# A change to a kernel

A Trainium2 kernel in raw Bass. Each change is traced through the code before it is run; then its result is given, and at the end why.

## The inputs

From the reference program:

~~~python
D_MODEL = 2048
BATCH = 1
SEQ = 512
DEPTH = 1
CTX_LEN = 256
GRID_W = 64
S5_WIDTH = 1024
S5_GROUP = 16
S5_GROUPS = S5_WIDTH // S5_GROUP
S5_STATE = 64
HY_WIDTH = 1024
HY_BANDS = 16
HY_POS_DIM = 1 + 2 * HY_BANDS
HY_HIDDEN = 64
HY_DECAY_TARGET = 1e-2
HY_FAST_PCT = 0.3
HY_SLOW_PCT = 1.5
SHORT_CONV = 3
D_FF = -(-8 * D_MODEL // (3 * 256)) * 256
IN_COLS = S5_WIDTH + 3 * HY_WIDTH + 2 * D_MODEL
N_ADA = 6
EPS = 1e-6
DT_MIN = 1e-3
DT_MAX = 1e-1
kernel_name = "hybrid_s5_hyena_prefix_dit_block"
~~~

The reference program's inputs, by name, type and shape:

~~~text
x: float32 [1, 512, 2048]
c: float32 [1, 2048]
ctx: float32 [1, 256, 2048]
c_ctx: float32 [2048]
w_ada: float32 [1, 2048, 12288]
b_ada: float32 [1, 12288]
norm_mix: float32 [1, 2048]
w_in: float32 [1, 2048, 8192]
s5_a_re: float32 [1, 2, 64, 64]
s5_a_im: float32 [1, 2, 64, 64]
s5_log_dt: float32 [1, 2, 64]
s5_b_re: float32 [1, 2, 64, 64, 16]
s5_b_im: float32 [1, 2, 64, 64, 16]
s5_c_re: float32 [1, 2, 64, 16, 64]
s5_c_im: float32 [1, 2, 64, 16, 64]
s5_d: float32 [1, 1024]
w_glu: float32 [1, 1024, 4096]
hy_conv_w: float32 [1, 3, 3072]
hy_conv_b: float32 [1, 3072]
hy_f1_w: float32 [1, 33, 64]
hy_f1_b: float32 [1, 64]
hy_f1_freq: float32 [1, 64]
hy_f2_w: float32 [1, 64, 64]
hy_f2_b: float32 [1, 64]
hy_f2_freq: float32 [1, 64]
hy_f3_w: float32 [1, 64, 2048]
hy_decay: float32 [1, 2, 1024]
hy_bias: float32 [1, 1024]
w_hy_out: float32 [1, 1024, 2048]
w_out: float32 [1, 2048, 2048]
norm_ffn: float32 [1, 2048]
w_ffn_in: float32 [1, 2048, 11264]
w_ffn_out: float32 [1, 5632, 2048]
norm_f: float32 [2048]
~~~

## The kernel

This version passes the check below. Parts that the changes do not touch are left out, as marked.

~~~python
import math
import numpy as np
import concourse.bass as bass
from concourse import mybir
P = 128
D = 2048
SEQ = 512
CTX = 256
GRID = 64
S5W = 1024
HYW = 1024
STATE = 64
# ... lines 13 to 18 left out
KT = D // P
# ... lines 20 to 85 left out
MUL, ADD, SUB = ALU.mult, ALU.add, ALU.subtract
# ... lines 87 to 102 left out
def block_kernel(nc, vecs_d, w_ac_d, w_ar_d, w_in_d, w_glu_d, w_hy_d, w_out_d, w_fi_d, w_fo_d, x_d, ctx_d,
                 s5a_d, s5b_d, s5c_d, filt_d, f3w_d, decay_d, postab_d,
# ... lines 105 to 130 left out
    ada = [at(f"ada_mix{j}", (24, 174, 190)[j], [P, KT, 2, P]) for j in range(3)]
# ... lines 132 to 215 left out
    postab2 = at("postab2", 57.5, [P, 8, 8 + GRID])
# ... lines 217 to 260 left out
    s_pos = sem("postab_loaded")
# ... lines 262 to 395 left out
    with nc.Block() as block:
        @block.sync
        def _(sp):
            def x_in(g):
                sp.dma_start(x_raw[:, 4 * g:4 * g + 4, :], x_d[:, 4 * g:4 * g + 4, :]).then_inc(s_x[g], 16)
            def ada_mix(c):
                if c >= 3:
                    sp.wait_ge(am_used, c - 2)
                sp.dma_start(ada[c % 3][:, :, :, :].rearrange("p j s m -> p (j s m)"), w_ac_d[c]).then_inc(am_in[c % 3], 16)
# ... lines 405 to 415 left out
            for c in range(3):
                ada_mix(c)
            tab_in(1)
            sp.dma_start(ident[:, :], ident_d).then_inc(s_id, 16)
            ada_mix(3)
            ada_mix(4)
# ... lines 422 to 425 left out
            for c in range(5, 11):
                ada_mix(c)
            sp.wait_ge(s_squ, 2 * KT)
            weights(0)
            ada_mix(11)
            weights(2)
            ada_mix(12)
            ada_mix(13)
            sp.wait_ge(kf_free, 8)
            weights(1)
            for c in range(14, KT):
                ada_mix(c)
# ... lines 438 to 505 left out
        def _(pool):
            pool.memset(ones[:, :], 1.0).then_inc(s_cmod, 1)
            pool.dma_start(postab[:, :, :], postab_d).then_inc(s_pos, 16)
# ... lines 509 to 577 left out
                pool.dma_start(l_d[t], Lst[t % 2][:, :]).then_inc(l_out, 16)
                if t + 2 < NS:
                    c_slot(t + 2)
                pool.wait_ge(l_out, 16 * (t + 1))
                if t >= 2:
                    pool.wait_ge(y_ps, t - 1)
                for g in range(4):
                    lags = bass.AP(tensor=l_d.tensor, offset=(P * t + 32 * g) * 15 * GROUP,
                                   ap=[[GROUP, CH], [15 * GROUP, GROUP], [1, P]])
                    pool.dma_start(TL[t % 2][:, g, :], lags).then_inc(t_in[t % 2], 16)
            def store_y(half, i0, i1):
                pool.wait_ge(y_ev, NS // 2 * (half + 1))
                for i in range(i0, i1):
                    pool.dma_start(y_v[32 * half:32 * half + 32, :, i, :].rearrange("g h c -> h g c"),
                                   U8[GROUP * i:GROUP * i + GROUP, 32 * half:32 * half + 32, NC_CTX:]).then_inc(y_out, 16)
            pool.wait_ge(rec_dn, 1)
            pool.wait_ge(sr_mv, 16)
            for c in range(2):
                silu_row(silu_g[c][:, :], 512 * c, 512)
            for r in range(3):
                ada_in(r)
            for r in gate_rows(P3):
                ada_in(r + 3)
            for t in range(NS):
                toeplitz(t)
                for r in gate_rows(P3 + 1 + t):
                    if r + 3 < N_GATE:
                        ada_in(r + 3)
                if 10 <= t < 14:
                    store_y(0, 2 * (t - 10), 2 * (t - 9))
            pool.wait_ge(y_ps, NS)
            pool.wait_ge(uh_out, 16 * ST)
            pool.wait_ge(x0_out, 16 * ST)
            def filter_spectrum(n):
                q, p = n // 2, n % 2
                if n >= 2:
                    pool.wait_ge(yv, n - 1)
                for e in range(2):
                    pool.dma_start(kfr[p][:, e, :, :], kf_d[2 * e + p, :, :, CW * q:CW * q + CW].rearrange("s p c -> p s c")
                                   ).then_inc(k_in[p], 16)
            store_y(1, 0, CH)
            pool.wait_ge(ada1_used, N_GATE)
            for s in range(2):
                pool.dma_start(tf_raw[:, s, :, :], tabs_d[s].rearrange("p (t k) -> p t k", t=4)).then_inc(tf_in[s], 16)
            pool.dma_start(uh[:, 0:4, :], uh_d[0:4].rearrange("c p t -> p c t")).then_inc(uh_in[0], 16)
            pool.wait_ge(y_out, 256)
            for c in range(4):
                pool.dma_start(y_st[c][:, :, :, :], y_d[2 * P * c:2 * P * c + 2 * P].rearrange("(c p) j i -> p c j i", p=P)
                               ).then_inc(y_in[c // 2], 16)
            for n in range(2):
                filter_spectrum(n)
            pool.dma_start(uh[:, 4:8, :], uh_d[4:8].rearrange("c p t -> p c t")).then_inc(uh_in[1], 16)
            for half in range(2):
                pool.dma_start(x0z[:, 4 * half:4 * half + 4, :],
                               x0_d[4 * half:4 * half + 4].rearrange("c p t -> p c t")).then_inc(x0_in[half], 16)
            pool.wait_ge(w_used, N_IN)
            for s in range(2):
                pool.dma_start(tg_raw[:, s, :, :, :].rearrange("p f e t -> p (f e t)"), tabs_d[2 + s]).then_inc(tg_in[s], 16)
            for n in range(2, 8):
                filter_spectrum(n)
            pool.wait_ge(pq_ps, 8)
            for r in range(N_GATE, 68):
                if N_GATE + 2 <= r < N_GATE + 4:
                    pool.wait_ge(yv, 5 + r - N_GATE)
                if r == N_GATE + 3:
                    silu_row(silu_m[:, 1024:2048], 1024, 1024)
                if r == 60:
                    pool.wait_ge(sr_mv, 64)
                    silu_row(silu_m[:, 0:1024], 0, 1024)
                ada_in(r)
            pool.wait_ge(w_used, H_OUT)
            pool.dma_start(postab2[:, :, :], postab_d).then_inc(s_pos, 16)
            def store_x(g):
                pool.wait_ge(o_free, 4 * g + 4)
                pool.dma_start(xs_d[:, 4 * g:4 * g + 4, :], xacc[:, 4 * g:4 * g + 4, :]).then_inc(xs_out, 16)
            for g in range(4):
                pool.dma_start(xacc[:, 4 * g:4 * g + 4, :], x_d[:, 4 * g:4 * g + 4, :]).then_inc(xa_in[g], 16)
                for r in range((68, 72, 80, 88)[g], (72, 80, 88, N_WIDE)[g]):
                    ada_in(r)
                if g:
                    store_x(g - 1)
            store_x(3)
            for r in range(N_WIDE, N_WIDE + 2):
                ada_in(r)
            def store_act(g):
                pool.wait_ge(ft_rd, g + 1)
                pool.dma_start(act_d[:, g, :], f_s[:, :]).then_inc(act_st[g % 2], 16)
            def pair_product(p):
                pool.wait_ge(fa_free, N_PLAIN + 6 * p + 6)
                pool.wait_ge(wz_free, 2 * p + 2)
                pool.tensor_tensor(f_s[:, :], f_s[:, :], u_sum[:, :], MUL).then_inc(ft_rd, 1)
            def load_act(c, part):
                k0, nk = CHUNKS[c][0:2]
                a, b = 4 * part, min(4 * part + 4, nk)
                pool.dma_start(a_raw[:, a:b, :], act_d[:, k0 + a:k0 + b, :]).then_inc(act_in[part], 16)
            def load_blocks(c):
                k0 = CHUNKS[c][0]
                for j, k, h, s in ((0, 0, 0, 0), (3, 0, 1, 0), (6, K_S, 1, 1), (1, K_S, 0, 2)):
                    pool.dma_start(b_raw[j][:, :, :], act_d[:, k0 + k:k0 + k + K_S, CW * h:CW * h + CW]).then_inc(act_in[s], 16)
            def stored(count):
                for b in range(2):
                    pool.wait_ge(act_st[b], 16 * count)
            for g in range(TILES - 1):
                if g == TILES - 2:
                    stored(7)
                    pool.wait_ge(w_used, N_D - 6)
                    load_act(0, 0)
                if g >= N_PLAIN:
                    pair_product(g - N_PLAIN)
                store_act(g)
                if 2 <= g < 32:
                    ada_in(N_WIDE + g)
            pool.wait_ge(w_used, N_D - 3)
            load_act(0, 1)
            pool.wait_ge(w_used, N_D)
            for half in range(2):
                for h in range(2):
                    pool.dma_start(xout[:, h, 8 * half:8 * half + 8, :],
                                   xs_d[:, 8 * half:8 * half + 8, CW * h:CW * h + CW]).then_inc(xs_in[half], 16)
            pair_product(N_PAIR - 1)
            store_act(TILES - 1)
            stored(23)
            for c in (1, 3):
                pool.wait_ge(w_used, N_D + D_FIRST[c - 1])
                load_blocks(c)
                pool.wait_ge(w_used, N_D + D_FIRST[c])
                for part in range(2):
                    load_act(c + 1, part)
            for h in range(2):
                pool.wait_ge(q_rs, 3 + h + 1)
                for k in range(N_POOL):
                    if h == 0:
                        pool.wait_ge(q_norm, KT + k + 1)
                    pool.tensor_tensor(xout[:, h, k, :], xout[:, h, k, :], rs_out[:, h, :], MUL).then_inc(q_rd, 1)
        @block.scalar
        def _(act):
            def split_hi(n):
                act.wait_ge(w_ld[slot(n)], 16 * loads[n])
                act.activation(hw_hi[slot(n)][:, :], hw_raw[slot(n)][:, :], ACT.Copy).then_inc(w_hi, 1)
            act.wait_ge(s_vec, 16)
            act.activation(silu_c[:, :, 0], vecs[:, V_C:V_C + KT], ACT.Silu)
            act.activation(silu_c[:, :, 1], vecs[:, V_CC:V_CC + KT], ACT.Silu).then_inc(s_silu, 1)
            act.activation(silu_k[:, :], vecs[:, V_C:V_C + KT], ACT.Silu).then_inc(s_silu, 1)
            def filter_sin(layer):
                act.wait_ge(s_h1a, layer + 1)
                if layer == 0:
                    ins = act.activation(fh[2][:, :], fh[0][:, :], ACT.Sin)
                else:
                    for r in range(2):
                        for s in range(2):
                            ins = act.activation(fh[3][HID * r:HID * r + HID, CW * s:CW * s + CW],
                                                 fh[0][HID * s:HID * s + HID, :], ACT.Sin)
                ins.then_inc(s_h1, 1)
            def square(k):
                if k >= 4:
                    act.wait_ge(s_squ, k - 3)
                if k >= KT:
                    act.wait_ge(s_xp, k - KT + 1)
                    act.activation(sqr[k % 4][:, :], x_raw[:, k - KT, :], ACT.Square).then_inc(s_sq, 1)
                else:
                    if k == 0:
                        act.wait_ge(s_ctx, 16)
                    act.activation(sqr[k % 4][:, 0:CTX], c_raw[:, k, :], ACT.Square).then_inc(s_sq, 1)
            def windows(t):
                if t >= 2:
                    act.wait_ge(s_tap, t - 1)
                for c in range(4):
                    act.activation(win[t % 2][c][:, :], decay[:, 512 * c:512 * c + 512], ACT.Exp,
                                   scale=vecs[:, V_NEGT + t:V_NEGT + t + 1]).then_inc(s_win, 1)
            def ada_rows(c):
                act.wait_ge(am_used, c + 1)
                act.activation(arow[c % 2][:, :], ps[6 + c % 2][:, 0:2 * P], ACT.Copy).then_inc(am_row, 1)
            def h_hi_tile(k):
                act.wait_ge(s_hv, k + 1)
                act.activation(h_hi[:, k, :], x_raw[:, k, :], ACT.Identity, bias=md[:, k, 0:1]).then_inc(s_hh, 1)
            def hc_hi_tile(k):
                act.wait_ge(cv_, k + 1)
                act.activation(hc_hi[:, k, :], c_raw[:, k, :], ACT.Identity, bias=md[:, k, 1:2]).then_inc(ch_, 1)
            filter_sin(0)
            act.wait_ge(s_dec, 32)
            act.activation(decay[:, :], decay[:, :], ACT.Abs).then_inc(s_absd, 1)
            act.wait_ge(s_absd, 1)
            filter_sin(1)
            windows(0)
            windows(1)
            ada_rows(0)
            ada_rows(1)
            windows(2)
            ada_rows(2)
            windows(3)
            ada_rows(3)
            for k in range(KT):
                square(k)
            ada_rows(4)
            for st in range(8):
                if 1 <= st < 5:
                    for k in range(KT + 4 * st - 4, KT + 4 * st):
                        square(k)
                if st == 4:
                    act.wait_ge(s_squ, 2 * KT)
                    act.activation(ssr[:, 0:SEQ], ps[4][:, :], ACT.Copy)
                    act.activation(ssr[:, SEQ:SEQ + CTX], ps[5][:, 0:CTX], ACT.Copy).then_inc(s_row, 1)
                if 2 <= st < 7:
                    ada_rows(3 + st)
                if st == 5:
                    act.wait_ge(s_var, 1)
                    act.activation(rt6[:, 2, :], rt6[:, 1, :], ACT.Sqrt).then_inc(s_sqrt, 1)
                if st == 6:
                    act.wait_ge(s_rsp, 1)
                    act.activation(rs_x[:, :], ps[5][:, :], ACT.Copy).then_inc(s_rs, 1)
                    act.activation(rs_c[:, :], ps[4][:, 0:CTX], ACT.Copy).then_inc(s_rs, 1)
                if st == 7:
                    h_hi_tile(0)
                    hc_hi_tile(0)
                    split_hi(0)
                    ada_rows(10)
                    ada_rows(11)
            for k in range(KT):
                if k < KT - 1:
                    h_hi_tile(k + 1)
                    hc_hi_tile(k + 1)
                if k == 0:
                    act.wait_ge(kf_free, 8)
                if k < 2:
                    split_hi(k + 1)
                if k < 4:
                    ada_rows(12 + k)
                if k >= 3 and k % 2 == 1:
                    split_hi(k // 2 + 2)
            def x_bank(u):
                return ps[u if u < U_K else (6, 0, 1, 2)[u - U_K]]
            def c_bank(u):
                return ps[4 + u // 2][:, CTX * (u % 2):CTX * (u % 2) + CTX] if u < U_K else ps[(7, 4, 5, 3)[u - U_K]][:, 0:CTX]
            def store_u(u):
                b = u % 2
                act.wait_ge(w_used, max(2 * u + 2, 2 * U_K))
                if u >= 2:
                    act.wait_ge(u_out[b], 16 * (u // 2))
                act.activation(u_st[b][:, :, NC_CTX:], x_bank(u)[:, :].rearrange("p (c j) -> p j c", j=CH), ACT.Copy)
                act.activation(u_st[b][:, :, 0:NC_CTX], c_bank(u).rearrange("p (c j) -> p j c", j=CH),
                               ACT.Copy).then_inc(u_fa, 1)
                act.wait_ge(u_fa, u + 1)
                act.dma_start(u_d[P * u:P * u + P], u_st[b][:, :, :]).then_inc(u_out[b], 16)
            act.wait_ge(s_par, 16)
            act.activation(lt[:, 0, :], s5a[:, 2, :], ACT.Exp).then_inc(lam_s, 1)
            def power_rows():
                for ri in range(2):
                    act.wait_ge(p_tr, ri + 1)
                    rows = ps[6 + ri][:, :].rearrange("p (k s) -> p k s", k=CH)
                    act.activation(p_st[0:64, ri, :, :], rows[0:64], ACT.Copy)
                    act.activation(p_st[64:128, ri, :, :], rows[64:128, ::-1, :], ACT.Copy).then_inc(p_cp, 1)
                act.wait_ge(p_cp, 2)
                for d in range(2):
                    for ri in range(2):
                        act.dma_start(p_d[:, ri, d].rearrange("a q s -> q a s"), p_st[64 * d:64 * d + 64, ri, :, :]).then_inc(p_out, 16)
            for u in range(U_K, U_H):
                for e in range(U_K if u == U_K else 1):
                    store_u(e if u == U_K else u - 1)
                if u == U_H - 1:
                    power_rows()
                split_hi(2 * u + 2)
                if u == U_K:
                    act.wait_ge(lam_z, 1)
                    act.activation(lt[:, 3, :], lt[:, 1, :], ACT.Exp).then_inc(lam_s, 1)
                    act.wait_ge(lam_z, 2)
                    act.activation(lt[:, 7, :], lt[:, 5, :], ACT.Sin)
                    act.activation(lt[:, 8, :], lt[:, 6, :], ACT.Sin).then_inc(lam_s, 1)
                split_hi(2 * u + 3)
            def chunk_inputs(t):
                act.wait_ge(xs_ps, 2 * t + 2)
                for a in range(2):
                    for ri in range(2):
                        for d in range(2):
                            src = ps[2 + d][64 * ri:64 * ri + 64, 0:4 * NCH].rearrange("p (q a c) -> p a c q", a=2, c=NCH)[:, a]
                            dst = X[64 * a:64 * a + 64, :, ri, NPAIR * d + 2 * t:NPAIR * d + 2 * t + 2]
                            if d == 0:
                                act.activation(dst, src, ACT.Copy)
                            else:
                                act.activation(dst[:, 0:NC_CTX, :], src[:, NC_CTX - 1::-1, :], ACT.Copy)
                                ins = act.activation(dst[:, NC_CTX:NCH, :], src[:, NCH - 1:NC_CTX - 1:-1, :], ACT.Copy)
                ins.then_inc(xs_ev, 1)
            for v in range(24):
                u = U_H + v
                if v == 0:
                    store_u(U_H - 1)
                if 2 <= v < 18:
                    chunk_inputs(v - 2)
                split_hi(2 * u + 2)
                split_hi(2 * u + 3)
            def gate_tile(g):
                b = g % 2
                act.wait_ge(w_used, 2 * (U_G + g) + 2)
                if g >= 2:
                    act.wait_ge(g_st[b], 16 * (g // 2))
                act.activation(gst[b][:, :], ps[b][:, :], ACT.Sigmoid).then_inc(g_free, 1)
                act.wait_ge(g_free, g + 1)
                act.dma_start(gates_d[g], gst[b][:, :]).then_inc(g_st[b], 16)
            def out_states(t):
                if t == 0:
# ... lines 877 to 1160 left out
        def _(dve):
# ... lines 1162 to 1188 left out
            def position(k):
                if k % 4 == 0:
                    dve.wait_ge(s_x[k // 4], 16)
                add_position(x_raw, postab, k).then_inc(s_xp, 1)
            def taps(t):
                w = win[t % 2]
                dve.wait_ge(f3_ps, 2 * t + 2)
                dve.wait_ge(s_win, 4 * t + 4)
                for c in range(4):
                    ins = tt(w[c][:, :], ps[c][:, :], w[c][:, :], MUL)
                ins.then_inc(f3_free, 1)
                dve.wait_ge(f3_free, t + 1)
                if t == 0:
                    for c in range(2, 4):
                        dve.memset(w[c][0:1, :], 0.0)
                    for c in range(2):
                        ins = tt(w[c][0:1, :], w[c][0:1, :], hyb[0:1, 512 * c:512 * c + 512], ADD)
                    link(ins)
                for half in range(2):
                    tt(taps_s[:, t, 512 * half:512 * half + 512], w[half][:, :], w[2 + half][:, :], ADD)
                    ins = tt(taps_d[:, t, 512 * half:512 * half + 512], w[half][:, :], w[2 + half][:, :], SUB)
                ins.then_inc(s_tap, 1)
            for j in range(4):
                ins = dve.memset(ps[4 + j][:, :], 0.0)
            ins.then_inc(s_pz, 1)
            dve.wait_ge(s_filt, 16)
            for layer in range(2):
                filter_argument(layer)
            dve.wait_ge(s_pos, 16)
            def mix_coefficients(c):
                dve.wait_ge(am_cmb, c + 1)
                ins = tt(md[:, c, :], ps[6 + c % 2][:, 2 * P:2 * P + 4], vecs[:, V_B4 + 4 * c:V_B4 + 4 * c + 4], ADD)
                link(ins)
                ts(mu[:, c, :], md[:, c, 2:4], 1.0, vecs[:, V_NM + c:V_NM + c + 1], ADD, MUL).then_inc(c_mod, 1)
                dve.wait_ge(c_mod, c + 1)
            def h_scaled(k):
                stt(x_raw[:, k, :], x_raw[:, k, :], mu[:, k, 0:1], rs_x[:, :], MUL, MUL).then_inc(s_hv, 1)
            def h_lo_tile(k):
                dve.wait_ge(s_hh, k + 1)
                stt(h_lo[:, k, :], x_raw[:, k, :], md[:, k, 0:1], h_hi[:, k, :].bitcast(F32), ADD, SUB).then_inc(s_hl, 1)
            def hc_scaled(k):
                if k == 0:
                    dve.wait_ge(s_squ, KT)
                stt(c_raw[:, k, :], c_raw[:, k, :], mu[:, k, 1:2], rs_c[:, :], MUL, MUL).then_inc(cv_, 1)
            def hc_lo_tile(k):
                dve.wait_ge(ch_, k + 1)
                stt(hc_lo[:, k, :], c_raw[:, k, :], md[:, k, 1:2], hc_hi[:, k, :].bitcast(F32), ADD, SUB).then_inc(cl_, 1)
            def block(k):
                h_scaled(k)
                hc_scaled(k)
                h_lo_tile(k)
                hc_lo_tile(k)
            def filter_fold(st):
                b = st % 2
                dve.wait_ge(kf_ps, st + 1)
                if st >= 2:
                    dve.wait_ge(kf_out[b], 16 * (st // 2))
                even, odd = ps[2 * b][:, :], kf_odd[b][:, :]
                link(dve.tensor_copy(odd, ps[2 * b + 1][:, :]))
                tt(kfs[b][:, 0, :], even, odd, ADD)
                tt(kfs[b][:, 1, :], even, odd, SUB).then_inc(kf_free, 1)
            taps(0)
            mix_coefficients(0)
            mix_coefficients(1)
            taps(1)
            taps(2)
            mix_coefficients(2)
            taps(3)
            mix_coefficients(3)
            for j in range(4):
                position(j)
            mix_coefficients(4)
            a, b, c, e, r = (rt6[:, j, :] for j in range(5))
            for st in range(8):
                if 1 <= st < 4:
                    for k in range(4 * st, 4 * st + 4):
                        position(k)
                if st == 5:
                    dve.wait_ge(s_ss, 1)
                    link(ts(a, ps[4][:, 0:6], 1.0 / D, EPS, MUL, ADD))
                    dve.reciprocal(b, a).then_inc(s_var, 1)
                if st == 7:
                    dve.wait_ge(s_rs, 2)
                    block(0)
                    split_lo(0)
                filter_fold(st)
                if st >= 3:
                    mix_coefficients(2 + st)
                if st == 5:
                    dve.wait_ge(s_sqrt, 1)
                    link(tt(e, c, c, MUL))
                    link(tt(e, e, a, MUL))
                    link(ts(e, e, -0.5, 1.5, MUL, ADD))
                    link(tt(r, e, c, MUL))
                    dve.wait_ge(s_id, 16)
                    for j in range(6):
                        ts(dg[:, j, :], ident[:, :], rt6[:, 4, j:j + 1], None, MUL).then_inc(s_dg, 1)
            mix_coefficients(10)
            for k in range(KT):
                if k < KT - 1:
                    block(k + 1)
                if k == 0:
                    mix_coefficients(11)
                if 2 <= k < 6:
                    mix_coefficients(10 + k)
                if k < 2:
                    split_lo(k + 1)
                if k >= 3 and k % 2 == 1:
                    split_lo(k // 2 + 2)
            a_re, a_im = s5a[:, 0, :], s5a[:, 1, :]
            L = [lt[:, j, :] for j in range(13)]
            def pole_angles():
                dve.wait_ge(lam_s, 1)
                tt(L[1], a_re, L[0], MUL).then_inc(lam_z, 1)
                link(tt(L[2], a_im, L[0], MUL))
                link(reduce_angle(L[5], L[4], L[2], 0.0))
                reduce_angle(L[6], L[4], L[2], math.pi / 2).then_inc(lam_z, 1)
            def pole_powers():
                dve.wait_ge(lam_s, 3)
                tt(lam_rr[:, 0, :], L[3], L[8], MUL)
                link(tt(lam_ii[:, 1, :], L[3], L[7], MUL))
                dve.tensor_copy(lam_rr[:, 1, :], lam_rr[:, 0, :])
                ts(lam_ii[:, 0, :], lam_ii[:, 1, :], -1.0, None, MUL)
                ts(L[9], lam_rr[:, 0, :], -1.0, None, ADD)
                tt(L[10], a_re, a_re, MUL)
                link(tt(L[11], a_im, a_im, MUL))
                link(tt(L[10], L[10], L[11], ADD))
                dve.reciprocal(L[10], L[10])
                tt(L[0], L[9], a_re, MUL)
                tt(L[1], lam_ii[:, 1, :], a_im, MUL)
                tt(L[2], lam_ii[:, 1, :], a_re, MUL)
                link(tt(L[3], L[9], a_im, MUL))
                tt(L[0], L[0], L[1], ADD)
                link(tt(L[2], L[2], L[3], SUB))
                tt(f_c[:, 0, :], L[0], L[10], MUL)
                tt(f_c[:, 1, :], L[2], L[10], MUL)
                dve.memset(pw[:, 0, 0, :], 1.0)
                dve.memset(pw[:, 1, 0, :], 0.0)
                dve.tensor_copy(pw[:, 0, 1, :], lam_rr[:, 0, :])
                link(dve.tensor_copy(pw[:, 1, 1, :], lam_ii[:, 1, :]))
                for k in range(2, CH + 1):
                    dst = pw[:, :, k, :] if k < CH else l8
                    tt(tmp2, pw[:, ::-1, k - 1, :], lam_ii[:, :, :], MUL)
                    link(tt(dst, pw[:, :, k - 1, :], lam_rr[:, :, :], MUL))
                    link(tt(dst, dst, tmp2, ADD))
                dve.sem_inc(s_pow, 1)
            tmp2, l8 = lt[:, 9:11, :], lt[:, 11:13, :]
            def readout_powers():
                f = [f_c[:, ri, :].unsqueeze(1).to_broadcast([P, CH, NDG]) for ri in range(2)]
                for ri, op in enumerate((SUB, ADD)):
                    tt(pq[:, ri, 0:CH, :], pw[:, ri, :, :], f[0], MUL)
                    link(tt(pt[:, :, :], pw[:, 1 - ri, :, :], f[1], MUL))
                    tt(pq[:, ri, CH, :], l8[:, ri, :], f_c[:, 0, :], MUL)
                    link(tt(tmp2[:, ri, :], l8[:, 1 - ri, :], f_c[:, 1, :], MUL))
                    tt(pq[:, ri, 0:CH, :], pq[:, ri, 0:CH, :], pt[:, :, :], op)
                    link(tt(pq[:, ri, CH, :], pq[:, ri, CH, :], tmp2[:, ri, :], op))
                for a in range(2):
                    r = slice(64 * a, 64 * a + 64)
                    for ri in range(2):
                        dve.tensor_copy(lam8[r, 0, ri, :], l8[r, 0, a::2])
                        ts(lam8[r, 1, ri, :], l8[r, 1, a::2], (1.0, -1.0)[ri], None, MUL)
                ts(pq[64:128, 0, :, :], pq[64:128, 0, :, :], -1.0, None, MUL).then_inc(s_pow, 1)
                dve.wait_ge(s_pow, 2)
            def ada_row(r):
                t, hf = ada_part(r)
                col = N_ADA0 + 8 * ADA_GROUP[t // 8] + t % 8
                coef = mod_x[:, col:col + 1]
                seed = coef if hf else vecs[:, V_BADA + col:V_BADA + col + 1]
                dve.wait_ge(ada1_in[row_slot(r)], 16 * row_loads(r))
                if r in (0, N_GATE, 2 * N_GATE):
                    dve.wait_ge(sr_mv, 48 + 16 * (r // N_GATE))
                if hf:
                    dve.wait_ge(ada1_used, r - N_GATE + 1 if r < 2 * N_GATE else r)
                w = row_buffer(r)
                if r < N_GATE:
                    link(dve.tensor_tensor_reduce(w[:, 0:512], w[:, 0:512], silu_g[0][:, :], 1.0, seed, MUL, ADD, coef))
                    ins = dve.tensor_tensor_reduce(w[:, 512:1024], w[:, 512:1024], silu_g[1][:, :], 1.0, coef, MUL, ADD, coef)
# ... lines 1366 to 1656 left out
            for m in range(KT):
# ... lines 1658 to 1665 left out
                if m == 0:
                    dve.wait_ge(s_pos, 32)
                if m % 4 == 0:
                    dve.wait_ge(xa_in[m // 4], 16)
                add_position(xacc, postab2, m).then_inc(s_xp, 1)
# ... lines 1671 to 1991 left out
        def _(pe):
# ... lines 1993 to 1999 left out
            def w_tile(t, k0=0):
                return lambda k: t[:, (k0 + k) * P:(k0 + k + 1) * P]
            def x_tile(t):
                return lambda k: t[:, k, :]
            pe.wait_ge(s_cmod, 1)
            def sums(k):
                pe.wait_ge(s_sq, k + 1)
                bank, w = (5, CTX) if k < KT else (4, SEQ)
                mm(ps[bank][32 * (k % 4):32 * (k % 4) + 1, 0:w], ones[:, 0:1], sqr[k % 4][:, 0:w], start=k % KT < 4,
                   stop=k % KT >= KT - 4, skip_group_check=True, tile_position=(0, 32 * (k % 4))).then_inc(s_squ, 1)
            def taps(t):
                if t == 0:
                    pe.wait_ge(s_f3w, 16)
                    pe.wait_ge(s_h1, 2)
                else:
                    pe.wait_ge(f3_free, t)
                for c in range(4):
                    r = slice(HID * (c % 2), HID * (c % 2) + HID)
                    ins = mm(ps[c][:, :], fh[3][r, P * t:P * t + P], f3w[r, 512 * (c // 2):512 * (c // 2) + 512],
                             start=True, stop=True, tile_position=(HID * (c % 2), 0))
                    if c >= 2:
                        ins.then_inc(f3_ps, 1)
            def ada_mix(c):
                pe.wait_ge(am_in[c % 3], 16 * (c // 3 + 1))
                if c >= 2:
                    pe.wait_ge(c_mod, c - 1)
                for j in range(KT):
                    g = j % 4
                    ins = mm(ps[6 + c % 2][32 * g:32 * g + 2, 0:2 * P], silu_c[:, j, :],
                             ada[c % 3][:, j, :, :].rearrange("p s m -> p (s m)"), start=j < 4, stop=j >= KT - 4,
                             skip_group_check=True, tile_position=(0, 32 * g))
                ins.then_inc(am_used, 1)
            def mix_columns(c):
                pe.wait_ge(am_row, c + 1)
                for v in range(2):
                    ins = mm(ps[6 + c % 2][:, 2 * P + 2 * v:2 * P + 2 * v + 2], arow[c % 2][:, P * v:P * v + P],
                             vecs[:, V_SEL:V_SEL + 2], start=True, stop=True)
                ins.then_inc(am_cmb, 1)
            def spectrum_of_filter(st):
                cs, f, half = 1 - st // 4, st // 2 % 2, st % 2
                if st % 4 == 0:
                    pe.wait_ge(s_tabf[cs], 16)
                if st >= 2:
                    pe.wait_ge(kf_free, st - 1)
                for t in range(4):
                    ins = mm(ps[2 * (st % 2) + t // 2][:, :], tab_f[cs][:, t, P * f:P * f + P],
                             (taps_s, taps_d)[cs][:, t, 512 * half:512 * half + 512], start=t % 2 == 0, stop=t % 2 == 1)
                ins.then_inc(kf_ps, 1)
            def filter_layer(w, x):
                for s in range(2):
                    r = slice(HID * s, HID * s + HID)
                    ins = mm(ps[0][r, 0:CW], w[r, :], x[r, :], start=True, stop=True, tile_position=(HID * s, HID * s))
                ins.then_inc(s_h1p, 1)
            pe.wait_ge(s_filt, 16)
            filter_layer(f1w, feats)
            pe.wait_ge(s_h1, 1)
            filter_layer(f2w, fh[2])
            pe.wait_ge(s_pz, 1)
            taps(0)
            pe.wait_ge(s_silu, 1)
            ada_mix(0)
            taps(1)
            mix_columns(0)
            ada_mix(1)
            mix_columns(1)
            ada_mix(2)
            taps(2)
            mix_columns(2)
            ada_mix(3)
            taps(3)
            mix_columns(3)
            ada_mix(4)
            for k in range(KT):
                sums(k)
            mix_columns(4)
            pe.wait_ge(s_tap, 4)
            for st in range(8):
                if st == 5:
                    pe.wait_ge(s_row, 1)
                    for j in range(6):
                        ins = mm(ps[4][:, j:j + 1], ssr[:, P * j:P * j + P], vecs[:, V_SEL:V_SEL + 1], start=True, stop=True)
                    ins.then_inc(s_ss, 1)
                spectrum_of_filter(st)
                if st >= 3:
                    mix_columns(2 + st)
                if 1 <= st < 5:
                    for k in range(KT + 4 * st - 4, KT + 4 * st):
                        sums(k)
                if st >= 2:
                    ada_mix(3 + st)
                if st == 6:
                    for j in range(6):
                        pe.wait_ge(s_dg, j + 1)
                        out = ps[5][:, P * j:P * j + P] if j < 4 else ps[4][:, P * (j - 4):P * (j - 4) + P]
                        ins = mm(out, ones[:, :], dg[:, j, :], start=True, stop=True)
                    ins.then_inc(s_rsp, 1)
            def units_by_k(k):
                n, s = k // 2, slot(k // 2)
                pe.wait_ge(w_lo, n + 1)
                pe.wait_ge(s_hl, k + 1)
                pe.wait_ge(cl_, k + 1)
                for u in range(U_K):
                    if k == 0 and u == 2:
                        pe.wait_ge(kf_free, 8)
                    c = slice((U_K * (k % 2) + u) * P, (U_K * (k % 2) + u + 1) * P)
                    wh, wl = hw_hi[s][:, c], hw_lo[s][:, c]
                    for j, (w, xt, ct_) in enumerate(((wh, h_hi, hc_hi), (wh, h_lo, hc_lo), (wl, h_hi, hc_hi))):
                        s0, s1 = k == 0 and j == 0, k == KT - 1 and j == 2
                        mm(ps[u][:, :], w, xt[:, k, :], start=s0, stop=s1)
                        ins = mm(ps[4 + u // 2][:, CTX * (u % 2):CTX * (u % 2) + CTX], w, ct_[:, k, :],
                                 start=s0 and u % 2 == 0, stop=s1, skip_group_check=True)
                if k % 2:
                    ins.then_inc(w_used, 1)
            ada_mix(11)
            mix_columns(10)
            pe.wait_ge(kf_free, 7)
            for k in range(KT):
                units_by_k(k)
                if k < 5:
                    mix_columns(11 + k)
                if k < 4:
                    ada_mix(12 + k)
            def half_unit(n, out, xh, xl, k0, first, last, nk=ST, each=None):
                pe.wait_ge(w_lo, n + 1)
                wh, wl = w_tile(hw_hi[slot(n)]), w_tile(hw_lo[slot(n)])
                for k in range(nk):
                    if each is not None:
                        pe.wait_ge(each[0], (each[1][k0 + k] if each[1] is PLACE else each[1] + k0 + k) + 1)
                    mm(out, wh(k), xh[:, k0 + k, :], start=first and k == 0, stop=False)
                    mm(out, wh(k), xl[:, k0 + k, :], start=False, stop=False)
                    ins = mm(out, wl(k), xh[:, k0 + k, :], start=False, stop=last and k == nk - 1)
                ins.then_inc(w_used, 1)
            def u_half(u, r):
                n, s = 2 * u + r, slot(2 * u + r)
                xb, cb = ps[(6, 0, 1, 2)[u - U_K]], ps[(7, 4, 5, 3)[u - U_K]]
                pe.wait_ge(w_lo, n + 1)
                if r == 0 and u > U_K:
                    pe.wait_ge(u_fa, (2, 4, 4)[u - U_K - 1])
                for k in range(ST):
                    kk = ST * r + k
                    wh, wl = w_tile(hw_hi[s])(k), w_tile(hw_lo[s])(k)
                    for j, (w, xt, ct_) in enumerate(((wh, h_hi, hc_hi), (wh, h_lo, hc_lo), (wl, h_hi, hc_hi))):
                        s0, s1 = kk == 0 and j == 0, kk == KT - 1 and j == 2
                        mm(xb[:, :], w, xt[:, kk, :], start=s0, stop=s1)
                        ins = mm(cb[:, 0:CTX], w, ct_[:, kk, :], start=s0, stop=s1)
                ins.then_inc(w_used, 1)
            def power_rows():
                pe.wait_ge(s_pow, 1)
                pe.wait_ge(u_fa, U_K + 1)
                for ri in range(2):
                    for k in range(CH):
                        ins = pe.transpose(ps[6 + ri][:, STATE * k:STATE * k + STATE], pw[0:64, ri, k, :], ident[0:64, 0:64])
                    ins.then_inc(p_tr, 1)
            for u in range(U_K, U_H):
                u_half(u, 0)
                u_half(u, 1)
                if u == U_H - 2:
                    power_rows()
            def chunk_inputs(t):
                pe.wait_ge(u8_in[t // 8], 128)
                if t:
                    pe.wait_ge(xs_ev, t)
                for d in range(2):
                    pe.wait_ge(mt_rd, 2 * t + d + 1)
                    for g in range(4):
                        ins = mm(ps[2 + d][:, NCH * g:NCH * g + NCH], MT[t % 2][d][:, g, :, :].rearrange("p r s -> p (r s)"), U8[:, 4 * t + g, :], start=True, stop=True)
                    ins.then_inc(xs_ps, 1)
            for v in range(24):
                u = U_H + v
                pe.wait_ge(*((u_fa, U_H - 2 + v) if v < 2 else (hy_free, v - 1)))
                if v == 1:
                    pe.wait_ge(u_fa, U_H)
                half_unit(2 * u, ps[u % 2][:, :], h_hi, h_lo, 0, True, False)
                half_unit(2 * u + 1, ps[u % 2][:, :], h_hi, h_lo, ST, False, True)
                if 1 <= v < 17:
                    chunk_inputs(v - 1)
            def lags(t):
                for d in range(2):
                    pe.wait_ge(cl_rd[d], t + 1)
                if t >= 2:
                    pe.wait_ge(ld_rd, t - 1)
                for n, (d, k0, k1, c0) in enumerate(((1, 1, 9, 0), (0, 0, 1, 7), (0, 1, 8, 8))):
                    for g in range(4):
                        ins = mm(ps[4 + 2 * (t % 2)][32 * g:32 * g + GROUP, GROUP * c0:GROUP * (c0 + k1 - k0)],
                                 c_st[t % 2][:, 16 + 4 * d + g, :], CL[t % 2][d][:, g, k0:k1, :].rearrange("p k h -> p (k h)"),
                                 start=n == 0, stop=n == 2, skip_group_check=True, tile_position=(0, 32 * g))
                ins.then_inc(l_ps, 1)
            def chunk_outputs(t):
                pe.wait_ge(xr_rd, t + 1)
                pe.wait_ge(t_in[t % 2], 64 * (t // 2 + 1))
                if t >= 2:
                    pe.wait_ge(p_cp, 2 + t - 1)
                for pair in range(2):
                    for step in range(3):
# ... lines 2194 to 2568 left out
    data = {
        "vecs": vecs, "w_ac": w_ac, "w_ar": w_ar, "w_in": w_in, "w_glu": w_glu,
        "w_hy": units(a["w_hy_out"][0]), "w_out": units(a["w_out"][0]), "w_fi": w_fi, "w_fo": w_fo,
        "x": cont(a["x"][0].T.reshape(KT, P, SEQ).transpose(1, 0, 2)),
        "ctx": cont(a["ctx"][0].T.reshape(KT, P, CTX).transpose(1, 0, 2)),
        "s5a": s5a, "s5b": s5b_slots, "s5c": s5c_slots,
# ... lines 2575 to 2599 left out
~~~

## The check

Each version is built for the chip and then run in the instruction-level simulator with its race detector on. The run must end, and the outputs must be finite and agree with the reference within bounds. A version can fail by a data race, a semaphore race, a deadlock, NaN or inf, wrong values, a read of memory that it has not written, or a refusal by the build. The simulator fills memory that was never written with NaN and refuses most reads of bytes that still belong to an earlier tile.

## Change 1, to the kernel above

~~~diff
--- before.py
+++ after.py
@@ -646,7 +646,7 @@
                     silu_row(silu_m[:, 0:1024], 0, 1024)
                 ada_in(r)
             pool.wait_ge(w_used, H_OUT)
-            pool.dma_start(postab2[:, :, :], postab_d).then_inc(s_pos, 16)
+            pool.dma_start(postab2[:, :, :], postab_d, accum_op=ADD).then_inc(s_pos, 16)
             def store_x(g):
                 pool.wait_ge(o_free, 4 * g + 4)
                 pool.dma_start(xs_d[:, 4 * g:4 * g + 4, :], xacc[:, 4 * g:4 * g + 4, :]).then_inc(xs_out, 16)
~~~

### Trace

1. The diff has one hunk, on the Pool queue after `pool.wait_ge(w_used, H_OUT)`. The load of `postab2` from `postab_d` gains `accum_op=ADD`. It touches the SBUF tensor `postab2` (`at("postab2", 57.5, [P, 8, 8 + GRID])`), the DRAM table `postab_d` and semaphore `s_pos`. Shape, address, issuing engine and the increment of 16 are unchanged.

2. Name and engine. `ADD` comes from `MUL, ADD, SUB = ALU.mult, ALU.add, ALU.subtract`, at module level, so it resolves inside the Pool function. Is an accumulating DMA allowed here? The Trainium skill's DMA page ties per-element accumulate to DMAs issued from GpSimd, and this one is on `pool`. The destination is `postab2[:, :, :]`, 128 x 8 x 72, with each element named once, so the warning on repeated destination elements does not apply. `postab_d` also fills `postab` on the same queue, so the source is a known one. No legality fault is visible in the printed lines.

3. Semaphore counts. `pool.dma_start(postab[:, :, :], postab_d).then_inc(s_pos, 16)` takes `s_pos` to 16, and the changed line takes it to 32. DVE has `dve.wait_ge(s_pos, 16)` before the first table's use and `if m == 0: dve.wait_ge(s_pos, 32)` before `add_position(xacc, postab2, m)`. The first wait passes long before the `w_used` threshold that gates the second load can be reached, because the DVE work after that wait feeds the projections. The full 16 more still arrive, so no wait is starved and no new meeting of increments arises.

4. Does the new operation need something the old one did not? A plain copy only writes its destination. An accumulate reads the destination, adds the source and writes it back, as the same skill page warns. The result is therefore old bytes plus table, and the question is what the old bytes are.

5. Who writes `postab2` before this point? The printed Pool section has only one line naming it as a destination, the changed one. The printed DVE memsets write `w[c][0:1, :]`, `ps[4 + j]` and parts of `pw`; the Pool one writes `ones`. None clears `postab2`. The first table goes to `postab`, a different tensor. Some lines are left out, so a clear there cannot be seen; but the passing version overwrote the buffer whole and had no need of one.

6. What do the bytes hold? The extent is 8 x 72 = 576 elements; at four bytes, 2304 bytes, or 2.25 KiB, from 57.5 to 59.75 KiB of each partition. Tensors are placed by hand with `at(...)`, for example `ada_mix0` at 24 KiB, of 16 x 2 x 128 elements. The load is held back by `pool.wait_ge(w_used, H_OUT)`, a count that PE raises after consuming weights. Such a wait on a plain load has a purpose if the region earlier held data used by those matmuls. The owner's `at` line is left out. On that reading, the bytes are finite leftovers of an earlier phase. If instead nothing had ever written there, the bytes would hold the simulator's NaN fill.

7. Could the new read race with the earlier owner's write? The wait that lets the old plain load overwrite the region must already place it after the owner's reads, and those follow the owner's writes. The accumulate starts after the same wait, on the same queue. It waits for nothing new, and no other access to these bytes between this DMA and `dve.wait_ge(s_pos, 32)` is printed. A race is not shown.

8. Does the leftover reach an output? For every `m` from 0 to 15, `add_position(xacc, postab2, m)` adds the table to `xacc`. At m = 0 the tiles come from `xa_in[0]`, at m = 8 from `xa_in[2]`, at m = 15 from `xa_in[3]`. `store_x(g)` then writes `xacc` to `xs_d`, and Pool later reloads `xs_d` into `xout`, multiplies by `rs_out` and so on. The residual stream thus carries the leftover in all 16 tiles. The first position addition, into `x_raw` from `postab`, stays right, so nothing cancels the error.

9. Weighing. Engine legality, counts and ordering close. The certain defect is that `postab2` becomes leftover plus table, with no printed initialisation. Since the gating wait points to reused working memory, finite corruption is the likeliest form, giving outputs off by far more than rounding. A complaint over unwritten or foreign bytes, or NaN, is second. The forecast is wrong values.

Verdict before the run: it gives wrong values (chance of passing: 4 in 100).

### Result

The version read memory that it had not written, or went out of bounds.

~~~text
RuntimeError: Attempt to read data for sbuf tensor postab2_213 (id: 170) accessed memory that's potentially conflicting with
  - gate_st0_140 (line 109, 
~~~

## Trying a fix

Steps 4 to 6 found this fault: the accumulate's read of postab2_213 (id: 170) meets bytes of gate_st0_140, whose entry (line 109) is cut. A repair can zero postab2 after the w_used wait and hold the DMA until that write completes.

~~~diff
--- before.py
+++ after.py
@@ -647,4 +647,6 @@
                 ada_in(r)
             pool.wait_ge(w_used, H_OUT)
+            pool.memset(postab2[:, :, :], 0.0).then_inc(s_cmod, 1)
+            pool.wait_ge(s_cmod, 2)
             pool.dma_start(postab2[:, :, :], postab_d, accum_op=ADD).then_inc(s_pos, 16)
             def store_x(g):
~~~

The memset makes every byte of postab2 its own and zero, so the sum equals the table. The wait for 2 on s_cmod counts the memsets of ones and postab2, and s_pos still reaches 32. PE's wait for 1 is untouched, since Pool adds the second count after the first. The risk is a left-out increment of s_cmod, which would weaken the new wait; its printed use makes that unlikely. Chance of passing: 86 in 100.

The patched version passed the check.

The run confirms that zeroing `postab2` behind the `w_used` wait lets the accumulate pass; it was not run on a chip. The patch cures the fault and keeps `accum_op=ADD`, with zero plus table giving the table. It adds a Pool memset and a wait before the load. The count of 2 on `s_cmod` rests on no left-out line raising it; the forecast says so.

## Why change 1 failed

The deciding rule is the check's own: most reads of bytes that still belong to an earlier tile are refused. Before the change the plain copy only wrote `postab2`, so it took the bytes over without reading them. A chip would be harmed too: the accumulate would give table plus leftover, and `add_position(xacc, postab2, m)` would carry that sum into the residual.

The trace in hindsight. Steps 4 to 6 reached the cause. Step 9 went wrong in ranking: it took "finite corruption" as the likeliest form and put "a complaint over unwritten or foreign bytes" second. Step 6 had already argued that an earlier phase owned those bytes, and under the check's rule the run stops at the DMA's own read, so no output is compared. Had the bytes never been written, the same absence of a writer would have made it a read of memory that it has not written, which the check fails too. Neither branch leads first to wrong values in the simulator.

Step 7 asked only whether the read could race with the owner's write. Being ordered after that write does not help: the read through `postab2` is still of another tensor's bytes. Step 8's path into the residual is what a chip would see, not what the simulator reports.

To carry over. When a plain load becomes an accumulating one, look for a write that covers the destination under its own name, made after the last use of any earlier tile on those bytes and finished before the DMA reads; if the space is shared by hand placement and there is no such write, expect this simulator to refuse the read before any value is compared.
